# A change to a kernel

A Trainium2 kernel in raw Bass for eight cores. Each change is traced through the code before it is run; then its result is given, and at the end why.

## The inputs

From the reference program:

~~~python
D_MODEL = 1024
BATCH = 1
SEQ = 512
DEPTH = 1
RMS_EPS = 1e-6
N_MOD = 6
POOL_WINDOWS = (2, 4, 8, 16)
POOL_WIDTH = D_MODEL // 2
POOL_GROUP = POOL_WIDTH // len(POOL_WINDOWS)
MLA_HEADS = 8
QK_NOPE = D_MODEL // 16
QK_ROPE = D_MODEL // 32
V_HEAD = D_MODEL // 16
Q_LORA = D_MODEL // 4
KV_LORA = D_MODEL // 8
ROPE_THETA = 10000.0
Q_BLOCK = 128
MLA_WIDTH = MLA_HEADS * V_HEAD
IN_WIDTH = POOL_WIDTH + Q_LORA + KV_LORA + QK_ROPE + 2 * D_MODEL
PEER_HEADS = 8
PEER_KEYS = 128
PEER_EXPERTS = PEER_KEYS * PEER_KEYS
PEER_QUERY = 256
PEER_TOPK = 16
PEER_CHUNK = 128
kernel_name = "hybrid_pool_mla_peer_block"
_drawn_inputs = setup_inputs
def setup_inputs(seed: int = 0) -> dict:
    key = jax.random.key(seed)
    ks = jax.random.split(key, 24)
    L, D = DEPTH, D_MODEL
    def nrm(k, shape, scale):
        return jax.random.normal(k, shape, jnp.float32) * scale
    def gain(k, shape):
        return 1.0 + nrm(k, shape, 0.01)
    return {
        "x": nrm(ks[0], (BATCH, SEQ, D), 1.0),
        "c": nrm(ks[1], (BATCH, D), 1.0),
        "w_ada": nrm(ks[2], (L, D, N_MOD * D), 0.5 * D ** -0.5),
        "b_ada": nrm(ks[3], (L, N_MOD * D), 0.01),
        "g_pre1": gain(ks[4], (L, D)),
        "g_post1": gain(ks[5], (L, D)),
        "w_in": nrm(ks[6], (L, D, IN_WIDTH), D ** -0.5),
        "w_pool_group": nrm(ks[7], (L, len(POOL_WINDOWS), POOL_GROUP, POOL_GROUP), POOL_GROUP ** -0.5),
        "pool_scale": 1.0 + nrm(ks[8], (L, POOL_WIDTH), 0.1),
        "w_pool_o": nrm(ks[9], (L, POOL_WIDTH, D), POOL_WIDTH ** -0.5),
        "g_q_lat": gain(ks[10], (L, Q_LORA)),
        "w_q_up": nrm(ks[11], (L, Q_LORA, MLA_HEADS * (QK_NOPE + QK_ROPE)), Q_LORA ** -0.5),
        "g_kv_lat": gain(ks[12], (L, KV_LORA)),
        "w_kv_up": nrm(ks[13], (L, KV_LORA, MLA_HEADS * (QK_NOPE + V_HEAD)), KV_LORA ** -0.5),
        "w_mla_o": nrm(ks[14], (L, MLA_WIDTH, D), MLA_WIDTH ** -0.5),
        "w_out": nrm(ks[15], (L, D, D), D ** -0.5),
        "g_pre2": gain(ks[16], (L, D)),
        "g_post2": gain(ks[17], (L, D)),
        "w_query": nrm(ks[18], (L, D, PEER_HEADS * PEER_QUERY), D ** -0.5),
        "sub_keys1": nrm(ks[19], (L, PEER_HEADS, PEER_KEYS, PEER_QUERY // 2), (PEER_QUERY // 2) ** -0.5),
        "sub_keys2": nrm(ks[20], (L, PEER_HEADS, PEER_KEYS, PEER_QUERY // 2), (PEER_QUERY // 2) ** -0.5),
        "expert_u": nrm(ks[21], (L, PEER_EXPERTS, D), D ** -0.5),
        "expert_v": nrm(ks[22], (L, PEER_EXPERTS, D), 0.1),
    }
def setup_inputs(seed=0):
    import zlib
    import numpy as np
    out = dict(_drawn_inputs(seed))
    spreads = {}
    factors = {'g_pre1': 3.284, 'g_post1': 3.279, 'g_q_lat': 8.0, 'g_kv_lat': 6.67, 'g_post2': 8.0}
    for name, (base, spread) in spreads.items():
        noise = np.random.default_rng([zlib.crc32(name.encode()), seed]).standard_normal(out[name].shape)
        drawn = base * np.exp(spread * noise) if base else spread * noise
        out[name] = __import__('jax').numpy.asarray(drawn.astype(out[name].dtype))
    for name, factor in factors.items():
        out[name] = (out[name] * factor).astype(out[name].dtype)
    return out
~~~

## The kernel

This version passes the check below. Parts that the changes do not touch are left out, as marked.

~~~python
from contextlib import ExitStack
import concourse.bass as bass
from concourse import mybir
F32 = mybir.dt.float32
U32 = mybir.dt.uint32
ALU = mybir.AluOpType
ACT = mybir.ActivationFunctionType
AX_X = mybir.AxisListType.X
CORES = 8
P = 128
SEQ, D = 512, 1024
TOK = SEQ // CORES
ND = D // P
HALF = 512
POOL_G = 4
PAST = 16
WIN = PAST + TOK
Q_LORA, KV_LORA, ROPE = 256, 128, 32
KVR = KV_LORA + ROPE
LATW = KVR + Q_LORA
HEADS, NOPE, VH = 8, 64, 64
QK = NOPE + ROPE
PAIRS = HEADS // 2
KCH = SEQ // P
SM_SCALE = float(QK) ** -0.5
EPS = 1e-6
RH, TOPK, KEYS = 8, 16, 128
RPAIRS = RH // 2
SLOTS = RPAIRS * TOPK
NEG = -3.0e38
KH = 2
W_POOL = 0
W_GATE = W_POOL + KH
W_PO = W_GATE + 2 * 2 * KH
W_MO = W_PO + 2
W_OUT = W_MO + 2
W_QUERY = W_OUT + 2 * KH
N_W = W_QUERY + RPAIRS * KH
RING = 8
SHIFT1, SCALE1, GATE1, SHIFT2, SCALE2, GATE2 = range(6)
CHUNKS = [(SCALE1, 0), (SHIFT1, 0), (SCALE1, 1), (SHIFT1, 1)]
CHUNKS += [(vec, half) for vec in (GATE1, SHIFT2, SCALE2, GATE2) for half in range(2)]
N_A = KH * len(CHUNKS)
A_ROWS = KH * 4
A_LAST = N_A - 2 * KH
STREAM = [("A", i) for i in range(A_ROWS)] + [("W", 0), ("W", 1)]
X_AFTER = (("A", 3), ("A", 5))
TABLES_AFTER = ("A", A_ROWS - 1)
STREAM += [("A", i) for i in range(A_ROWS, A_ROWS + 4)] + [("W", i) for i in range(W_GATE, W_GATE + 4)]
for _i in range(4, 8, 2):
    STREAM += [("A", A_ROWS + _i + _j) for _j in range(2)] + [("W", W_GATE + _i + _j) for _j in range(2)]
STREAM += [("W", i) for i in range(W_PO, W_QUERY)]
STREAM += [("A", i) for i in range(A_ROWS + W_PO - W_GATE, A_LAST)]
STREAM += [("W", i) for i in range(W_QUERY, N_W)]
STREAM += [("A", i) for i in range(A_LAST, N_A)]
PLACE = {block: j for j, block in enumerate(STREAM)}
assert len(PLACE) == N_W + N_A
GAINS = (GATE1, SCALE2, GATE2)
ROWS_BANK = (4, 5, 4, 6)
GAIN_BANK = (7, None, 5, 1)
Q_AT = 192
NB = 8
TAB = {}
TABW = 0
for _name, _n in (("wq", 2 * HEADS * P), ("rope_k", 2 * KCH * ROPE), ("wgr", POOL_G * P), ("wv", HEADS * VH),
                  ("band", POOL_G * TOK), ("gkv", KV_LORA), ("rope_q", TOK), ("psc", POOL_G), ("gq", 2), ("place", 1)):
    TAB[_name] = slice(TABW, TABW + _n)
    TABW += _n
KEEPW = 2 * P + TOPK
ROWW = SEQ + 3 * D
LATE_ADA = (6, 9, 12, 15)
assert len(LATE_ADA) == N_A - A_LAST
NWD = 4
def build(nc, xa_in, xw_in, x_rows, cg_in, b_ada, wstream, lat_w, tab_in, k_upT, keep_in, row_in, keys, expert_uv, out):
    base = (nc.sbuf_base + 31) // 32 * 32
    ctx = ExitStack()
    with ctx:
        def sem(name):
            return ctx.enter_context(nc.semaphore(name))
        def at(name, kb, shape, dt=F32):
            return nc.alloc_sbuf_tensor_at(name, shape, dt, offset=base + int(kb * 1024))
        bank = [ctx.enter_context(nc.psum_tensor(f"bank{i}", [P, HALF], F32)) for i in range(8)]
# ... lines 83 to 109 left out
        kvbias = at("kvbias", 83, [P, KVR])
        xpool = at("xpool", 84, [WIN, HALF])
        mx = at("mx", 86, [P, POOL_G, TOK])
        ypT = at("ypT", 87, [P, POOL_G, TOK])
# ... lines 114 to 116 left out
        rq = at("rq", 90, [P, TOK])
        shift_bc = at("shift_bc", 90.5, [P, ND, P])
        sqw = at("sqw", 96.5, [P, ND, WIN])
        rtmp = at("rtmp", 96.5, [P, 2, KCH, ROPE])
        sqk = at("sqk", 97.5, [P, KV_LORA])
        rxw = at("rxw", 99, [P, WIN])
        csm = at("csm", 100.5, [P, 3, ND])
        mcol = at("mcol", 100.59375, [P, 2, ND])
        nmax = at("nmax", 100.71875, [P, PAIRS])
        rsum = at("rsum", 100.75, [P, PAIRS])
        rinv = at("rinv", 100.78125, [P, PAIRS])
        rrow = at("rrow", 100.8125, [P, KCH])
        kss = at("kss", 100.84375, [P, KCH])
        stat = at("stat", 100.875, [P, 8])
        eps = at("eps", 100.90625, [P, 1])
        SSZ, SSH, SSY, SPARE = 0, 1, 2, 3
        ring = at("ring", 101, [P, RING, 4, HALF])
        mod = at("mod", 165, [P, 6, D])
        sg = at("sg", 165, [P, 2, HALF])
        rows = at("rows", 189, [1, ROWW])
        token = rows[:, 0:SEQ]
        gains = rows[:, SEQ:ROWW].rearrange("p (i n) -> p i n", i=3)
        h = at("h", 203, [P, HALF])
        ones = at("ones", 205, [P, P])
        keep = at("keep", 205.5, [P, KEEPW])
        ident = keep[:, 0:P]
        fold = keep[:, P:2 * P]
        iota = keep[:, 2 * P:KEEPW]
        raw = at("raw", 0, [P, NB, 2, D])
        key_sb = at("key_sb", 64, [P, 2 * RH, KEYS])
        wd = at("wd", 72, [P, NWD, TOK])
        actv = at("actv", 73, [P, SLOTS])
        gel = at("gel", 73.25, [P, SLOTS])
        wg = at("wg", 73.5, [P, SLOTS])
        top_v = at("top_v", 73.75, [P, 2, TOPK])
        top_i = at("top_i", 73.875, [P, 2, TOPK], U32)
        top_if = at("top_if", 74, [P, 2, TOPK])
        best_v = at("best_v", 74.125, [P, TOPK])
        best_c = at("best_c", 74.1875, [P, TOPK], U32)
        best_ab = at("best_ab", 74.25, [P, 2, TOPK], U32)
        best_abf = at("best_abf", 74.375, [P, 2, TOPK])
        picks = at("picks", 74.5, [P, 2, TOPK])
        gexp = at("gexp", 74.625, [P, 2, TOPK])
        gsum = at("gsum", 74.75, [P, 2])
        gate = at("gate", 74.8125, [P, 2, TOPK])
        eidx = at("eidx", 75, [P, RPAIRS, TOPK], U32)
        last_idx = at("last_idx", 75.5, [P, 2], U32)
        junk = at("junk", 76, [P, HALF])
        xn2 = at("xn2", 78, [P, HALF])
        xn2d = at("xn2d", 80, [P, 2, HALF])
        mT = at("mT", 84, [P, 4, 2, TOK])
        xn2T = at("xn2T", 86, [P, 4, 2, TOK])
        sc = at("sc", 90.5, [P, RPAIRS, 2, KEYS])
        qT = at("qT", 94.5, [P, 2, 2, TOK])
        sc2 = at("sc2", 95.5, [P, 2, KEYS])
        cand = at("cand", 96.5, [P, 2, TOPK, TOPK])
        qrow = at("qrow", 98.5, [P, 2 * KEYS])
        cand2 = at("cand2", 99.5, [P, TOPK * TOPK])
        s_c = sem("c_loaded")
        s_xw = sem("x_window_loaded")
        s_x = [sem(f"x_loaded{i}") for i in range(2)]
        s_bias = sem("bias_loaded")
# ... lines 179 to 247 left out
        s_mT = sem("mT_ready")
        s_sq = sem("row_squares_summed")
        s_ss = sem("row_squares_folded")
        s_h1 = sem("h_updated")
        s_xn2 = sem("x2_normed")
        s_xtr = sem("x2_transposed")
        s_xT = sem("x2T_ready")
        s_dupp = sem("x2_doubled_psum")
        s_dup = sem("x2_doubled")
        s_qrow = sem("query_rows")
        s_qtr = sem("query_transposed")
        s_qT = sem("query_ready")
        s_scr = sem("scores_psum")
        s_sc = sem("scores_ready")
        s_eidx = sem("experts_picked")
        s_bv = sem("picks_shifted")
        s_ge = sem("picks_exp")
        s_gate = sem("gates_ready")
        s_last_v = sem("last_v_gathered")
        s_got = [sem(f"expert_gathered{i}") for i in range(NB)]
        s_dot = sem("expert_dot")
        s_gelu = sem("expert_gelu")
        s_wg = sem("expert_gated")
        s_wd = sem("expert_weight")
        s_y = sem("expert_added")
        s_fin = sem("out_ready")
        s_out = [sem(f"out_stored{i}") for i in range(2)]
        s_chain = sem("dve_chain")
        halves = [slice(c * HALF, (c + 1) * HALF) for c in range(2)]
        tiles = [slice(e * TOK, (e + 1) * TOK) for e in range(2)]
        block = ctx.enter_context(nc.Block())
        def ring_ready(kind, b):
            j = PLACE[kind, b]
            return s_ring[j % RING], 16 * (j // RING + 1)
        def ring_slot(kind, b):
            return PLACE[kind, b] % RING
        def multiplied(b):
            return s_wused, b + 1
        @block.sync
        def _(sp):
            for j, (kind, b) in enumerate(STREAM):
                if j >= RING:
                    k0, b0 = STREAM[j - RING]
                    sp.wait_ge(s_ada if k0 == "A" else s_wused, b0 + 1)
                sp.dma_start(ring[:, j % RING, :, :], wstream[j].rearrange("p (k n) -> p k n", k=4)
                             ).then_inc(s_ring[j % RING], 16)
                if j == 0:
                    sp.dma_start(xw[:], xw_in).then_inc(s_xw, 16)
                if (kind, b) in X_AFTER:
                    i = X_AFTER.index((kind, b))
                    k = slice(4 * i, 4 * i + 4)
                    sp.dma_start(xa[:, k, :], xa_in[:, k, :]).then_inc(s_x[i], 16)
                    sp.dma_start(latw[:, k, :], lat_w[:, k, :]).then_inc(s_lat_w[i], 16)
                if (kind, b) == TABLES_AFTER:
                    sp.dma_start(tab[:], tab_in).then_inc(s_tab, 16)
                    sp.dma_start(wkT[:], k_upT).then_inc(s_wk, 16)
                    sp.dma_start(keep[:], keep_in).then_inc(s_keep, 16)
                    sp.dma_start(rows[:], row_in).then_inc(s_rows, 16)
                if (kind, b) == ("A", A_ROWS + 5):
                    sp.dma_start(h[:], x_rows).then_inc(s_row, 16)
                if (kind, b) == ("A", A_LAST - 1):
                    sp.wait_ge(s_ctxp, 1)
                    sp.dma_start(key_sb[:], keys).then_inc(s_keys, 16)
            sp.wait_ge(s_fin, 1)
            sp.dma_start(out[:, 0:HALF // 2], h[:, 0:HALF // 2]).then_inc(s_out[0], 16)
            sp.wait_ge(s_out[0], 16)
            sp.wait_ge(s_out[1], 16)
        @block.gpsimd
        def _(pool):
            nc.gpsimd.memset(mod[:, 0:2, :], 0.0).then_inc(s_init, 1)
            nc.gpsimd.memset(ones[:], 1.0).then_inc(s_init, 1)
            nc.gpsimd.memset(mod[:, 2:6, :], 0.0).then_inc(s_init, 1)
            nc.gpsimd.memset(eps[:], EPS).then_inc(s_init, 1)
            for half in range(2):
                for k in range(4 * half, 4 * half + 4):
                    if k == 0:
                        continue
                    pool.wait_ge(s_sqx, k + 1)
                    if k >= 2:
                        pool.wait_ge(s_sqs, k - 1)
                    nc.gpsimd.tensor_tensor(sqx[:, 0, :], sqx[:, 0, :], sqx[:, k, :], ALU.add).then_inc(s_sqs, 1)
                pool.wait_ge(s_modc, 2 * half + 2)
                for k in range(4 * half, 4 * half + 4):
                    nc.gpsimd.tensor_copy(shift_bc[:, k, :], mcol[:, 1, k:k + 1].to_broadcast([P, P])).then_inc(s_sbc, 1)
            for n in range(SLOTS):
                p, k = divmod(n, TOPK)
                if k == 0:
                    pool.wait_ge(s_eidx, p + 1)
                if n >= NB:
                    pool.wait_ge(s_y, n - NB + 1)
                if n < SLOTS - 1:
                    index = bass.IndirectOffsetOnAxis(ap=eidx[:, p, k:k + 1], axis=0)
                    nc.gpsimd.indirect_dma_start(raw[:, n % NB].rearrange("p a d -> p (a d)"), None, expert_uv, index
                                                 ).then_inc(s_got[n % NB], 16)
                    continue
                pool.wait_ge(s_eidx, RPAIRS + 1)
                for i, loaded in enumerate((s_got[n % NB], s_last_v)):
                    index = bass.IndirectOffsetOnAxis(ap=last_idx[:, i:i + 1], axis=0)
                    nc.gpsimd.indirect_dma_start(raw[:, n % NB, i, :], None,
                                                 expert_uv.rearrange("e (i d) -> (e i) d", i=2), index).then_inc(loaded, 16)
        @block.scalar
        def _(act):
            a = nc.scalar
            a.dma_start(csm[:, 0:2, :], cg_in).then_inc(s_c, 16)
            act.wait_ge(s_init, 1)
            a.dma_start(mod[0:1, 0:2, :], b_ada[0:2, :].unsqueeze(0)).then_inc(s_bias, 16)
            act.wait_ge(s_c, 16)
            a.activation(csm[:, 2, :], csm[:, 0, :], ACT.Sigmoid).then_inc(s_sig_c, 1)
            act.wait_ge(s_init, 3)
            a.dma_start(mod[0:1, 2:6, :], b_ada[2:6, :].unsqueeze(0)).then_inc(s_bias_rows, 16)
            act.wait_ge(s_xw, 16)
            a.activation(sqw[:], xw[:], ACT.Square).then_inc(s_sqw, 1)
            act.wait_ge(s_var, 1)
            a.activation(rxw[:], rxw[:], ACT.Sqrt).then_inc(s_std, 1)
            for kh in range(KH):
                act.wait_ge(s_x[kh], 16)
                for k in range(4 * kh, 4 * kh + 4):
                    a.activation(sqx[:, k, :], xa[:, k, :], ACT.Square).then_inc(s_sqx, 1)
                act.wait_ge(s_modc, 2 * kh + 1)
                for k in range(4 * kh, 4 * kh + 4):
# ... lines 368 to 373 left out
            act.wait_ge(s_qraw, 1)
            a.activation(sqq[:], qlT[:], ACT.Square).then_inc(s_qsq, 1)
            for i in range(KCH):
                act.wait_ge(s_lat, i + 1)
                if i:
                    act.wait_ge(s_kss, i)
                a.activation(sqk[:], lat[:, i, 0:KV_LORA], ACT.Square, accum_out=kss[:, i:i + 1]).then_inc(s_kss, 1)
            act.wait_ge(s_var, 3)
            a.activation(kss[:], kss[:], ACT.Sqrt).then_inc(s_std, 1)
# ... lines 383 to 412 left out
            a.activation(mT[:], bank[1][:].rearrange("p (k e t) -> p k e t", k=4, e=2), ACT.Copy).then_inc(s_mT, 1)
            def squares(rows, col):
                a.activation(junk[:], rows, ACT.Square, accum_out=stat[:, col:col + 1]).then_inc(s_sq, 1)
            def sqrt_table():
                a.activation(stat[:, SPARE:SPARE + 1], eps[:], ACT.Sqrt)
            def root(col, n):
                act.wait_ge(s_ss, n)
                a.activation(stat[:, col:col + 1], bank[7][:, 0:1], ACT.Sqrt, bias=eps[:], scale=1.0 / D
                             ).then_inc(s_std, 1)
# ... lines 422 to 426 left out
            act.wait_ge(s_h1, 1)
            act.wait_ge(s_sq, 1)
            squares(h[:], SSH)
            root(SSH, 2)
# ... lines 431 to 445 left out
            def picks_exp(p):
                act.wait_ge(s_bv, p + 1)
                a.activation(gexp[:, 1, :], gexp[:, 0, :], ACT.Exp).then_inc(s_ge, 1)
            query(0)
            for e in range(2):
                act.wait_ge(s_dupp, e + 1)
                a.activation(xn2d[:, e, :], bank[6 if e == 0 else 1][:], ACT.Copy).then_inc(s_dup, 1)
            query(1)
            picks_exp(0)
            query(2)
            query(3)
            for n in range(SLOTS):
                p, k = divmod(n, TOPK)
                col = slice(n, n + 1)
                act.wait_ge(s_dot, n + 1)
                a.activation(gel[:, col], actv[:, col], ACT.Gelu_apprx_tanh).then_inc(s_gelu, 1)
                act.wait_ge(s_gelu, n + 1)
                if k == 0:
                    act.wait_ge(s_gate, p + 1)
                a.activation(wg[:, col], gate[:, p % 2, k:k + 1], ACT.Copy, scale=gel[:, col]).then_inc(s_wg, 1)
                act.wait_ge(s_wg, n + 1)
                if n >= NWD:
                    act.wait_ge(s_y, n - NWD + 1)
                a.activation(wd[:, n % NWD, :], fold[:, 0:TOK], ACT.Copy, scale=wg[:, col]).then_inc(s_wd, 1)
                if k == 3 and p + 1 < RPAIRS:
                    picks_exp(p + 1)
            sqrt_table()
            act.wait_ge(s_y, SLOTS)
            act.wait_ge(s_sq, 2)
            squares(bank[0][:], SSY)
            root(SSY, 3)
            act.wait_ge(s_fin, 2)
            a.dma_start(out[:, HALF // 2:], h[:, HALF // 2:]).then_inc(s_out[1], 16)
        @block.vector
        def _(dve):
            v = nc.vector
            count = [0]
            def link(ins):
                count[0] += 1
                ins.then_inc(s_chain, 1)
                dve.wait_ge(s_chain, count[0])
            def scaled(o, rows, r, g):
                return v.scalar_tensor_tensor(o, rows, r, g, ALU.mult, ALU.mult)
            def mean(o, sums, n):
                v.tensor_scalar(o, sums, 1.0 / n, EPS, ALU.mult, ALU.add).then_inc(s_var, 1)
            def ada_block(i):
                q, kh = divmod(i, KH)
                vec, half = CHUNKS[q]
                m = mod[:, vec, halves[half]]
                dve.wait_ge(*ring_ready("A", i))
                for k in range(4):
                    last = v.scalar_tensor_tensor(m, ring[:, ring_slot("A", i), k, :],
                                                  csm[:, 2, 4 * kh + k:4 * kh + k + 1], m, ALU.mult, ALU.add)
                    if k < 3:
                        link(last)
                last.then_inc(s_ada, 1)
                dve.wait_ge(s_ada, i + 1)
            def ada_columns(q):
                dve.wait_ge(s_adc, q + 1)
                vec, half = CHUNKS[q]
                cols = slice(4 * half, 4 * half + 4)
                if vec == SCALE1:
                    v.scalar_tensor_tensor(mcol[:, 0, cols], bank[7][:, 0:4], 1.0, csm[:, 1, cols], ALU.add, ALU.mult
                                           ).then_inc(s_modc, 1)
                else:
                    v.tensor_copy(mcol[:, 1, cols], bank[7][:, 0:4]).then_inc(s_modc, 1)
            def ada_rows(vec):
                n = (GATE1, SHIFT2, SCALE2, GATE2).index(vec)
                dve.wait_ge(s_adp, n + 1)
                m, s = mod[:, vec, 0:HALF], bank[ROWS_BANK[n]][:]
                if vec == SHIFT2:
                    last = v.tensor_copy(m, s)
                else:
                    link(v.tensor_copy(m, bank[GAIN_BANK[n]][:]))
                    last = v.scalar_tensor_tensor(m, s, 1.0 if vec == SCALE2 else 0.0, m, ALU.add, ALU.mult)
                last.then_inc(s_mod, 1)
# ... lines 522 to 534 left out
            def normed(k):
                v.tensor_scalar(xw[:, k, :], xw[:, k, :], mcol[:, 0, k:k + 1], mcol[:, 1, k:k + 1],
                                ALU.mult, ALU.add).then_inc(s_xn, 1)
            for half in range(2):
                if half:
# ... lines 540 to 557 left out
            for i in range(KCH):
                dve.wait_ge(s_kvp, i + 1)
                v.scalar_tensor_tensor(lat[:, i, :], bank[2 + i][:, 0:KVR], rrow[:, i:i + 1], kvbias[:],
                                       ALU.mult, ALU.add).then_inc(s_lat, 1)
            dve.wait_ge(s_tab, 16)
            dve.wait_ge(s_qsum, 1)
# ... lines 564 to 566 left out
            HR = ROPE // 2
# ... lines 568 to 581 left out
            four = [t.unsqueeze(2).to_broadcast([P, KCH, 4, ROPE]) for t in (rtmp[:, 0], rtmp[:, 1])]
            v.tensor_tensor(kr4[:], four[0], four[1], ALU.add).then_inc(s_kr4, 1)
            dve.wait_ge(s_bias_rows, 16)
            ada_block(8)
            dve.wait_ge(s_qup, 1)
            rot = [NOPE, P]
            v.scalar_tensor_tensor(qh[rot[0]:rot[1]], bank[4][rot[0]:rot[1], :].rearrange("p (h t) -> p h t", h=HEADS),
                                   SM_SCALE, rope_q_sb[rot[0]:rot[1], :].unsqueeze(1).to_broadcast([P - NOPE, HEADS, TOK]),
                                   ALU.mult, ALU.mult).then_inc(s_qrot, 1)
            dve.wait_ge(s_krtr, 1)
            v.tensor_copy(krT[NOPE:P, :], bank[3][NOPE:P, :]).then_inc(s_krT, 1)
# ... lines 593 to 597 left out
            for p in range(PAIRS):
                dve.wait_ge(s_att, p + 1)
                link(v.tensor_tensor(bank[2 + p][:], bank[2 + p][:], mask[:], ALU.add))
                v.tensor_reduce(nmax[:, p:p + 1], bank[2 + p][:], AX_X, ALU.max, negate=True).then_inc(s_max, 1)
            for p in range(PAIRS):
                dve.wait_ge(s_exp, p + 1)
                link(v.reciprocal(rinv[:, p:p + 1], rsum[:, p:p + 1]))
                v.tensor_scalar(pr[:, p, :], pr[:, p, :], rinv[:, p:p + 1], None, ALU.mult).then_inc(s_pn, 1)
            for p in (1, 3):
                dve.wait_ge(s_ptr, p + 1)
# ... lines 608 to 618 left out
            dve.wait_ge(s_sg, 2)
            v.tensor_tensor(sg[:, 0, :], bank[2][:], sg[:, 0, :], ALU.mult).then_inc(s_ma, 1)
            dve.wait_ge(*multiplied(W_MO + 1))
            link(v.tensor_tensor(sg[:, 1, :], bank[3][:], sg[:, 1, :], ALU.mult))
            dve.wait_ge(s_ma, 1)
            v.tensor_tensor(sg[:, 0, :], sg[:, 0, :], sg[:, 1, :], ALU.add).then_inc(s_mg, 1)
            ada_rows(SHIFT2)
            dve.wait_ge(s_mod, 2)
            def rstd_rows(col, n):
                r = stat[:, col:col + 1]
                dve.wait_ge(s_std, n)
                link(v.reciprocal(r, r))
                return r
            link(scaled(xn2[:], bank[2][:], rstd_rows(SSZ, 5), mod[:, GATE1, 0:HALF]))
            dve.wait_ge(s_row, 16)
            v.tensor_tensor(h[:], h[:], xn2[:], ALU.add).then_inc(s_h1, 1)
            for i in range(16, A_LAST):
                ada_block(i)
# ... lines 637 to 639 left out
            link(scaled(xn2[:], h[:], rstd_rows(SSH, 6), mod[:, SCALE2, 0:HALF]))
            v.tensor_tensor(xn2[:], xn2[:], mod[:, SHIFT2, 0:HALF], ALU.add).then_inc(s_xn2, 1)
            def top16(pieces):
                for vals, idx, src, rest in pieces:
# ... lines 644 to 655 left out
            def spread(t, dim):
                return t.unsqueeze(dim).to_broadcast([P, TOPK, TOPK])
            def spread2(t, dim):
                return t.unsqueeze(dim).to_broadcast([P, 2, TOPK, TOPK])
            def route(p):
                dve.wait_ge(s_sc, p + 1)
                top16([(top_v[:, s, :], top_i[:, s, :], sc[:, p, s, :], sc2[:, s, :]) for s in range(2)])
                v.tensor_copy(top_if[:], top_i[:])
                sums = cand[:, 0, :, :]
                link(v.tensor_tensor(sums, spread(top_v[:, 0, :], 2), spread(top_v[:, 1, :], 1), ALU.add))
                top16([(best_v, best_c, sums.rearrange("p a b -> p (a b)"), cand2[:])])
                if p:
                    dve.wait_ge(s_ge, p)
                v.tensor_tensor(gexp[:, 0, :], best_v[:], best_v[:, 0:1].to_broadcast([P, TOPK]), ALU.subtract
                                ).then_inc(s_bv, 1)
                v.tensor_scalar(best_ab[:, 0, :], best_c[:], 4, None, ALU.logical_shift_right)
                link(v.tensor_scalar(best_ab[:, 1, :], best_c[:], TOPK - 1, None, ALU.bitwise_and))
                link(v.tensor_copy(best_abf[:], best_ab[:]))
                for s in range(2):
                    last = v.tensor_tensor(cand[:, s], spread(best_abf[:, s, :], 2), spread(iota, 1), ALU.is_equal)
                link(last)
                for s in range(2):
                    last = v.tensor_tensor(cand[:, s], cand[:, s], spread(top_if[:, s, :], 1), ALU.mult)
                link(last)
                link(v.tensor_reduce(picks[:].rearrange("p s k -> p (s k)"), cand[:].rearrange("p s k a -> p (s k) a"),
                                     AX_X, ALU.add))
                v.scalar_tensor_tensor(eidx[:, p, :], picks[:, 0, :], float(KEYS), picks[:, 1, :], ALU.mult, ALU.add
                                       ).then_inc(s_eidx, 1)
                if p == RPAIRS - 1:
                    dve.wait_ge(s_eidx, RPAIRS)
                    last_pick = eidx[:, p, TOPK - 1:TOPK]
                    v.tensor_scalar(last_idx[:, 0:1], last_pick, 2.0, None, ALU.mult)
                    v.tensor_scalar(last_idx[:, 1:2], last_pick, 2.0, 1.0, ALU.mult, ALU.add).then_inc(s_eidx, 1)
            def gates(p):
                dve.wait_ge(s_ge, p + 1)
                link(v.tensor_reduce(gsum[:, 0:1], gexp[:, 1, :], AX_X, ALU.add))
                link(v.reciprocal(gsum[:, 1:2], gsum[:, 0:1]))
                if p >= 2:
                    dve.wait_ge(s_wg, TOPK * (p - 1))
                v.tensor_scalar(gate[:, p % 2, :], gexp[:, 1, :], gsum[:, 1:2], None, ALU.mult).then_inc(s_gate, 1)
            route(0)
            gates(0)
            dve.wait_ge(s_dup, 2)
            for n in range(SLOTS):
                p, k = divmod(n, TOPK)
                dve.wait_ge(s_got[n % NB], 16 * (n // NB + 1))
                v.scalar_tensor_tensor(raw[:, n % NB, 0, :], raw[:, n % NB, 0, :], 1.0,
                                       xn2d[:].rearrange("p e n -> p (e n)"), ALU.mult, ALU.mult,
                                       accum_out=actv[:, n:n + 1]).then_inc(s_dot, 1)
                if n in LATE_ADA:
                    ada_block(A_LAST + LATE_ADA.index(n))
                if n == LATE_ADA[-1] + 4:
                    ada_rows(GATE2)
                if k == 2 and p + 1 < RPAIRS:
                    route(p + 1)
                if k == 5 and p + 1 < RPAIRS:
                    gates(p + 1)
            dve.wait_ge(s_mod, 4)
            dve.wait_ge(s_sq, 3)
            v.tensor_tensor(xn2[:], bank[0][:], mod[:, GATE2, 0:HALF], ALU.mult)
            r = rstd_rows(SSY, 7)
            for i in range(2):
                cols = slice(i * HALF // 2, (i + 1) * HALF // 2)
                v.scalar_tensor_tensor(h[:, cols], xn2[:, cols], r, h[:, cols], ALU.mult, ALU.add).then_inc(s_fin, 1)
        @block.tensor
        def _(pe):
            def matmul(o, l, r, first, last):
                return nc.tensor.matmul(o, l, r, start=bool(first), stop=bool(last))
            def weights(b):
                pe.wait_ge(*ring_ready("W", b))
                return ring[:, ring_slot("W", b), :, :]
            pe.wait_ge(s_init, 2)
            pe.wait_ge(s_sqw, 1)
            for k in range(ND):
                last = matmul(bank[1][:, 0:WIN], ones[:], sqw[:, k, :], k == 0, k == ND - 1)
            last.then_inc(s_wss, 1)
            def ada_sum_columns(q):
                pe.wait_ge(s_ada, KH * (q + 1))
                if q:
                    pe.wait_ge(s_modc, q)
                vec, half = CHUNKS[q]
                for k in range(4):
                    col = half * HALF + k * P
                    last = matmul(bank[7][:, k:k + 1], mod[:, vec, col:col + P], ones[:, 0:1], True, True)
                last.then_inc(s_adc, 1)
            def ada_sum_rows(n):
                vec = (GATE1, SHIFT2, SCALE2, GATE2)[n]
                pe.wait_ge(s_ada, A_ROWS + 4 * (n + 1))
                if GAIN_BANK[n]:
                    pe.wait_ge(s_rows, 16)
                    for e in range(2):
                        matmul(bank[GAIN_BANK[n]][tiles[e], :], ones[0:1, 0:TOK], gains[:, GAINS.index(vec), halves[e]],
                               True, True)
                for e in range(2):
                    last = matmul(bank[ROWS_BANK[n]][tiles[e], :], ones[:, 0:TOK], mod[:, vec, halves[e]], True, True)
                last.then_inc(s_adp, 1)
            def beside(o, l, r, clears, last):
                return nc.tensor.matmul(o, l, r, start=bool(clears), stop=bool(last), skip_group_check=True)
            def latents(k):
                pe.wait_ge(s_xs, k + 1)
                for i in range(KCH):
                    last = beside(bank[2 + i][:, 0:KVR], xa[:, k, i * P:(i + 1) * P], latw[:, k, 0:KVR], k == 0, k == ND - 1)
                    if k == ND - 1:
                        last.then_inc(s_kvp, 1)
            def q_latents(k):
                pe.wait_ge(s_xn, k + 1)
                for i in range(2):
                    last = beside(bank[2 + i][:, Q_AT:Q_AT + TOK], latw[:, k, KVR + i * P:KVR + (i + 1) * P],
                                  xw[:, k, PAST:WIN], False, k == ND - 1)
                if k == ND - 1:
                    last.then_inc(s_qp, 1)
            def kv_bias(k):
                pe.wait_ge(s_sbc, k + 1)
                last = matmul(bank[1][:, 0:KVR], shift_bc[:, k, :], latw[:, k, 0:KVR], k == 0, k == ND - 1)
                if k == ND - 1:
                    last.then_inc(s_kvb, 1)
# ... lines 772 to 790 left out
            def packed(lhsT, b, o, k0, first, final):
                w = [weights(b), weights(b + 1)]
                for j in range(4):
                    for e in range(2):
                        last = matmul(o[tiles[e], :], lhsT(k0 + j), w[e][:, j, :], first and j == 0, final and j == 3)
                        if j == 3:
                            last.then_inc(s_wused, 1)
            def gate_half(g, kh):
                if kh == 0:
                    pe.wait_ge(*((s_var, 2) if g == 0 else (s_kvbias, 1)))
                packed(lambda k: xw[:, k, PAST:WIN], W_GATE + 4 * g + 2 * kh, bank[g], 4 * kh, kh == 0, kh == 1)
            pe.wait_ge(s_modc, 4)
# ... lines 803 to 806 left out
            def pool_half(kh):
                w = weights(W_POOL + kh)
                for j in range(4):
                    last = matmul(bank[6][0:WIN, :], xw[:, 4 * kh + j, :], w[:, j, :], kh + j == 0, kh and j == 3)
                last.then_inc(s_wused, 1)
# ... lines 812 to 834 left out
            pe.wait_ge(s_var, 4)
            matmul(bank[7][:], ones[0:1, :], token, True, True).then_inc(s_keypos, 1)
            def score_rope(p, first, final):
                return matmul(bank[2 + p][:], qh[NOPE:P, 2 * p:2 * p + 2, :], krT[NOPE:P, :], first, final)
            def score_latent(p, first, final):
                return matmul(bank[2 + p][:], qa[:, 2 * p:2 * p + 2, :], kvT[:], first, final)
# ... lines 841 to 846 left out
            for p in range(3):
                score_latent(p, False, True).then_inc(s_att, 1)
            score_rope(3, True, False)
            score_latent(3, False, True).then_inc(s_att, 1)
            gate_half(0, 0)
            for p in range(PAIRS):
# ... lines 853 to 883 left out
            def turn(rows, o, n, signal):
                for k in range(n):
                    last = nc.tensor.transpose(o[:, k * P:(k + 1) * P], rows[:, k * P:(k + 1) * P], ident)
                last.then_inc(signal, 1)
# ... lines 888 to 890 left out
            for kh in range(KH):
                packed(lambda k: mT[:, k % 4, k // 4, :], W_OUT + 2 * kh, bank[2], 4 * kh, kh == 0, kh == 1)
            def fold_squares(col, n):
                pe.wait_ge(s_sq, n)
                matmul(bank[7][:, 0:1], fold, stat[:, col:col + 1], True, True).then_inc(s_ss, 1)
            fold_squares(SSZ, 1)
            fold_squares(SSH, 2)
            pe.wait_ge(s_mod, 2)
            ada_sum_rows(2)
            pe.wait_ge(s_xn2, 1)
            turn(xn2[:], bank[3], 4, s_xtr)
            for e in range(2):
                matmul(bank[6 if e == 0 else 1][:], fold[tiles[e], :], xn2[tiles[e], :], True, True).then_inc(s_dupp, 1)
            pe.wait_ge(s_xT, 1)
            for p in range(RPAIRS):
                if p >= 2:
                    pe.wait_ge(s_qrow, p - 1)
                for kh in range(KH):
                    w = weights(W_QUERY + KH * p + kh)
                    for j in range(4):
                        for e in range(2):
                            last = matmul(bank[2 + p % 2][tiles[e], 0:2 * KEYS], xn2T[:, j, kh, :],
                                          w[:, j, e * 2 * KEYS:(e + 1) * 2 * KEYS], kh + j == 0, kh and j == 3)
                    last.then_inc(s_wused, 1)
                pe.wait_ge(s_qrow, p + 1)
                if p:
                    pe.wait_ge(s_qT, p)
                else:
                    pe.wait_ge(s_mod, 3)
                turn(qrow, bank[4], 2, s_qtr)
                pe.wait_ge(s_qT, p + 1)
                if p:
                    pe.wait_ge(s_sc, p)
                else:
                    pe.wait_ge(s_keys, 16)
                for s in range(2):
                    for e in range(2):
                        last = matmul(bank[5][tiles[e], s * KEYS:(s + 1) * KEYS], qT[:, s, e, :],
                                      key_sb[:, s * RH + 2 * p + e, :], True, True)
                last.then_inc(s_scr, 1)
            def expert(n):
                pe.wait_ge(s_wd, n + 1)
                pe.wait_ge(*((s_last_v, 16) if n == SLOTS - 1 else (s_got[n % NB], 16 * (n // NB + 1))))
                for e in range(2):
                    last = matmul(bank[0][tiles[e], :], wd[:, n % NWD, :], raw[:, n % NB, 1, halves[e]],
                                  n == 0, n == SLOTS - 1)
                last.then_inc(s_y, 1)
            for n in range(SLOTS):
                expert(n)
                if n == LATE_ADA[-1] + 2:
                    ada_sum_rows(3)
            fold_squares(SSY, 3)
def kernel(**inputs):
    import numpy as np
    import concourse.bacc as bacc
    from concourse.bass_utils import run_bass_kernel_spmd
    a = {k: np.ascontiguousarray(v) for k, v in inputs.items()}
    f = np.float32
    def blocks(w):
        rows, cols = w.shape
        b = w.reshape(rows // HALF, 4, P, cols // HALF, HALF).transpose(3, 0, 2, 1, 4)
        return b.reshape(cols // HALF, rows // HALF, P, 4 * HALF)
    w_in = a["w_in"][0]
    KV0 = HALF + Q_LORA
    KR0 = KV0 + KV_LORA
    G0 = KR0 + ROPE
    def stream():
        ada = blocks(a["w_ada"][0])
        modulation = np.concatenate([ada[2 * vec + half] for vec, half in CHUNKS])
        gates = blocks(w_in[:, G0:])
        parts = [blocks(w_in[:, 0:HALF])[0]]
        for g in range(2):
            parts += list(gates[2 * g:2 * g + 2].transpose(1, 0, 2, 3))
        parts += list(blocks(a["w_pool_o"][0])) + list(blocks(a["w_mla_o"][0]))
        parts += list(blocks(a["w_out"][0]).transpose(1, 0, 2, 3)) + list(blocks(a["w_query"][0]))
        weights = np.concatenate(parts)
        return np.stack([(modulation if kind == "A" else weights)[i] for kind, i in STREAM])
    def swapped(w):
        return np.concatenate([w[..., ROPE // 2:], w[..., :ROPE // 2]], -1)
    def chunks(w):
        return w.reshape(-1, P, w.shape[-1]).transpose(1, 0, 2)
    lat_w = chunks(np.concatenate([w_in[:, KV0:G0], w_in[:, HALF:KV0]], -1))
    qu = a["w_q_up"][0].reshape(Q_LORA, HEADS, QK)
    q_up = np.concatenate([qu, swapped(qu[..., NOPE:])], -1).reshape(2, P, HEADS, P).transpose(1, 0, 2, 3)
    kvu = a["w_kv_up"][0].reshape(KV_LORA, HEADS, NOPE + VH)
    inv = f(1) / (f(10000.0) ** (np.arange(0, ROPE, 2, dtype=f) / f(ROPE)))
    ang = np.arange(SEQ, dtype=f)[:, None] * inv[None, :].astype(f)
    cos, sin = np.cos(ang).astype(f), np.sin(ang).astype(f)
    cos, sin = np.concatenate([cos, cos], 1), np.concatenate([-sin, sin], 1)
    def band(first):
        b = np.zeros((WIN, POOL_G, TOK), f)
        for g, w in enumerate((2, 4, 8, 16)):
            for t in range(TOK):
                n = min(first + t + 1, w)
                b[PAST + t - n + 1:PAST + t + 1, g, t] = f(1) / f(n)
                b[PAST + t, g, t] -= f(1)
        return b
# ... lines 988 to 990 left out
    fold = np.tile(np.eye(TOK, dtype=f), (2, 2))
# ... lines 992 to 1025 left out
    for core in range(CORES):
# ... lines 1027 to 1031 left out
    for name in order:
        v = in_maps[0][f"in_{name}"]
        args.append(nc.dram_tensor(f"in_{name}", v.shape, mybir.dt.from_np(v.dtype), kind="ExternalInput").ap())
    args.append(nc.dram_tensor("out_0", (P, HALF), F32, kind="ExternalOutput").ap())
# ... lines 1036 to 1040 left out
~~~

## The check

Each version is built for the chip and then run in the instruction-level simulator with its race detector on. The run must end, and the outputs must be finite and agree with the reference within bounds. A version can fail by a data race, a semaphore race, a deadlock, NaN or inf, wrong values, a read of memory that it has not written, or a refusal by the build. The simulator fills memory that was never written with NaN and refuses most reads of bytes that still belong to an earlier tile.

## Change 1, to the kernel above

~~~diff
--- before.py
+++ after.py
@@ -60,6 +60,10 @@
 GAIN_BANK = (7, None, 5, 1)
 Q_AT = 192
 NB = 8
+TAIL = 3
+FULL = SLOTS - TAIL
+LAST = SLOTS - 1
+QUARTER = HALF // 2
 TAB = {}
 TABW = 0
 for _name, _n in (("wq", 2 * HEADS * P), ("rope_k", 2 * KCH * ROPE), ("wgr", POOL_G * P), ("wv", HEADS * VH),
@@ -129,7 +133,7 @@
         kss = at("kss", 100.84375, [P, KCH])
         stat = at("stat", 100.875, [P, 8])
         eps = at("eps", 100.90625, [P, 1])
-        SSZ, SSH, SSY, SPARE = 0, 1, 2, 3
+        SSZ, SSH, SSY, SPARE = 0, 1, 2, 4
         ring = at("ring", 101, [P, RING, 4, HALF])
         mod = at("mod", 165, [P, 6, D])
         sg = at("sg", 165, [P, 2, HALF])
@@ -160,7 +164,8 @@
         gsum = at("gsum", 74.75, [P, 2])
         gate = at("gate", 74.8125, [P, 2, TOPK])
         eidx = at("eidx", 75, [P, RPAIRS, TOPK], U32)
-        last_idx = at("last_idx", 75.5, [P, 2], U32)
+        last_idx = at("last_idx", 75.5, [P, 2, TAIL], U32)
+        quarter_idx = at("quarter_idx", 75.53125, [P, 4], U32)
         junk = at("junk", 76, [P, HALF])
         xn2 = at("xn2", 78, [P, HALF])
         xn2d = at("xn2d", 80, [P, 2, HALF])
@@ -263,7 +268,10 @@
         s_bv = sem("picks_shifted")
         s_ge = sem("picks_exp")
         s_gate = sem("gates_ready")
-        s_last_v = sem("last_v_gathered")
+        s_last_u = [sem(f"last_u_gathered{i}") for i in range(TAIL)]
+        s_last_v = [sem(f"last_v_gathered{i}") for i in range(TAIL - 1)]
+        s_quarter = [sem(f"last_v_columns_gathered{i}") for i in range(2)]
+        s_y_part = sem("first_columns_added")
         s_got = [sem(f"expert_gathered{i}") for i in range(NB)]
         s_dot = sem("expert_dot")
         s_gelu = sem("expert_gelu")
@@ -329,22 +337,33 @@
                 pool.wait_ge(s_modc, 2 * half + 2)
                 for k in range(4 * half, 4 * half + 4):
                     nc.gpsimd.tensor_copy(shift_bc[:, k, :], mcol[:, 1, k:k + 1].to_broadcast([P, P])).then_inc(s_sbc, 1)
-            for n in range(SLOTS):
+            for n in range(FULL):
                 p, k = divmod(n, TOPK)
                 if k == 0:
                     pool.wait_ge(s_eidx, p + 1)
                 if n >= NB:
                     pool.wait_ge(s_y, n - NB + 1)
-                if n < SLOTS - 1:
-                    index = bass.IndirectOffsetOnAxis(ap=eidx[:, p, k:k + 1], axis=0)
-                    nc.gpsimd.indirect_dma_start(raw[:, n % NB].rearrange("p a d -> p (a d)"), None, expert_uv, index
-                                                 ).then_inc(s_got[n % NB], 16)
-                    continue
-                pool.wait_ge(s_eidx, RPAIRS + 1)
-                for i, loaded in enumerate((s_got[n % NB], s_last_v)):
-                    index = bass.IndirectOffsetOnAxis(ap=last_idx[:, i:i + 1], axis=0)
-                    nc.gpsimd.indirect_dma_start(raw[:, n % NB, i, :], None,
-                                                 expert_uv.rearrange("e (i d) -> (e i) d", i=2), index).then_inc(loaded, 16)
+                index = bass.IndirectOffsetOnAxis(ap=eidx[:, p, k:k + 1], axis=0)
+                nc.gpsimd.indirect_dma_start(raw[:, n % NB].rearrange("p a d -> p (a d)"), None, expert_uv, index
+                                             ).then_inc(s_got[n % NB], 16)
+            pool.wait_ge(s_eidx, RPAIRS + 1)
+            uv_rows = expert_uv.rearrange("e (i d) -> (e i) d", i=2)
+            for t in range(TAIL):
+                n = FULL + t
+                pool.wait_ge(s_y, n - NB + 1)
+                index = bass.IndirectOffsetOnAxis(ap=last_idx[:, 0, t:t + 1], axis=0)
+                nc.gpsimd.indirect_dma_start(raw[:, n % NB, 0, :], None, uv_rows, index).then_inc(s_last_u[t], 16)
+            for t in range(TAIL - 1):
+                n = FULL + t
+                index = bass.IndirectOffsetOnAxis(ap=last_idx[:, 1, t:t + 1], axis=0)
+                nc.gpsimd.indirect_dma_start(raw[:, n % NB, 1, :], None, uv_rows, index).then_inc(s_last_v[t], 16)
+            quarter_rows = expert_uv.rearrange("e (i d) -> (e i) d", i=8)
+            for part in range(2):
+                for e in range(2):
+                    q = 2 * e + part
+                    index = bass.IndirectOffsetOnAxis(ap=quarter_idx[:, q:q + 1], axis=0)
+                    nc.gpsimd.indirect_dma_start(raw[:, LAST % NB, 1, q * QUARTER:(q + 1) * QUARTER], None, quarter_rows,
+                                                 index).then_inc(s_quarter[part], 16)
         @block.scalar
         def _(act):
             a = nc.scalar
@@ -470,9 +489,14 @@
                 if k == 3 and p + 1 < RPAIRS:
                     picks_exp(p + 1)
             sqrt_table()
-            act.wait_ge(s_y, SLOTS)
             act.wait_ge(s_sq, 2)
-            squares(bank[0][:], SSY)
+            for part in range(2):
+                act.wait_ge(*((s_y_part, 1) if part == 0 else (s_y, SLOTS)))
+                cols = slice(part * QUARTER, (part + 1) * QUARTER)
+                if part:
+                    act.wait_ge(s_sq, 3)
+                a.activation(junk[:, cols], bank[0][:, cols], ACT.Square, accum_out=stat[:, SSY + part:SSY + part + 1]
+                             ).then_inc(s_sq, 1)
             root(SSY, 3)
             act.wait_ge(s_fin, 2)
             a.dma_start(out[:, HALF // 2:], h[:, HALF // 2:]).then_inc(s_out[1], 16)
@@ -683,9 +707,13 @@
                                        ).then_inc(s_eidx, 1)
                 if p == RPAIRS - 1:
                     dve.wait_ge(s_eidx, RPAIRS)
-                    last_pick = eidx[:, p, TOPK - 1:TOPK]
-                    v.tensor_scalar(last_idx[:, 0:1], last_pick, 2.0, None, ALU.mult)
-                    v.tensor_scalar(last_idx[:, 1:2], last_pick, 2.0, 1.0, ALU.mult, ALU.add).then_inc(s_eidx, 1)
+                    last_picks = eidx[:, p, TOPK - TAIL:TOPK]
+                    v.tensor_scalar(last_idx[:, 0, :], last_picks, 2.0, None, ALU.mult)
+                    v.tensor_scalar(last_idx[:, 1, :], last_picks, 2.0, 1.0, ALU.mult, ALU.add)
+                    for q in range(4):
+                        last = v.tensor_scalar(quarter_idx[:, q:q + 1], eidx[:, p, TOPK - 1:TOPK], 8.0, 4.0 + q,
+                                               ALU.mult, ALU.add)
+                    last.then_inc(s_eidx, 1)
             def gates(p):
                 dve.wait_ge(s_ge, p + 1)
                 link(v.tensor_reduce(gsum[:, 0:1], gexp[:, 1, :], AX_X, ALU.add))
@@ -698,7 +726,7 @@
             dve.wait_ge(s_dup, 2)
             for n in range(SLOTS):
                 p, k = divmod(n, TOPK)
-                dve.wait_ge(s_got[n % NB], 16 * (n // NB + 1))
+                dve.wait_ge(*((s_got[n % NB], 16 * (n // NB + 1)) if n < FULL else (s_last_u[n - FULL], 16)))
                 v.scalar_tensor_tensor(raw[:, n % NB, 0, :], raw[:, n % NB, 0, :], 1.0,
                                        xn2d[:].rearrange("p e n -> p (e n)"), ALU.mult, ALU.mult,
                                        accum_out=actv[:, n:n + 1]).then_inc(s_dot, 1)
@@ -711,8 +739,10 @@
                 if k == 5 and p + 1 < RPAIRS:
                     gates(p + 1)
             dve.wait_ge(s_mod, 4)
-            dve.wait_ge(s_sq, 3)
-            v.tensor_tensor(xn2[:], bank[0][:], mod[:, GATE2, 0:HALF], ALU.mult)
+            for part in range(2):
+                dve.wait_ge(s_sq, 3 + part)
+                cols = slice(part * QUARTER, (part + 1) * QUARTER)
+                v.tensor_tensor(xn2[:, cols], bank[0][:, cols], mod[:, GATE2, cols], ALU.mult)
             r = rstd_rows(SSY, 7)
             for i in range(2):
                 cols = slice(i * HALF // 2, (i + 1) * HALF // 2)
@@ -930,16 +960,26 @@
                 last.then_inc(s_scr, 1)
             def expert(n):
                 pe.wait_ge(s_wd, n + 1)
-                pe.wait_ge(*((s_last_v, 16) if n == SLOTS - 1 else (s_got[n % NB], 16 * (n // NB + 1))))
+                pe.wait_ge(*((s_got[n % NB], 16 * (n // NB + 1)) if n < FULL else (s_last_v[n - FULL], 16)))
                 for e in range(2):
-                    last = matmul(bank[0][tiles[e], :], wd[:, n % NWD, :], raw[:, n % NB, 1, halves[e]],
-                                  n == 0, n == SLOTS - 1)
+                    last = beside(bank[0][tiles[e], :], wd[:, n % NWD, :], raw[:, n % NB, 1, halves[e]], n == 0, False)
                 last.then_inc(s_y, 1)
-            for n in range(SLOTS):
+            for n in range(LAST):
                 expert(n)
                 if n == LATE_ADA[-1] + 2:
                     ada_sum_rows(3)
-            fold_squares(SSY, 3)
+            pe.wait_ge(s_wd, SLOTS)
+            for part in range(2):
+                pe.wait_ge(s_quarter[part], 32)
+                for e in range(2):
+                    q = 2 * e + part
+                    last = beside(bank[0][tiles[e], part * QUARTER:(part + 1) * QUARTER], wd[:, LAST % NWD, :],
+                                  raw[:, LAST % NB, 1, q * QUARTER:(q + 1) * QUARTER], False, True)
+                last.then_inc(s_y_part if part == 0 else s_y, 1)
+            for part in range(2):
+                pe.wait_ge(s_sq, 3 + part)
+                last = matmul(bank[7][:, 0:1], fold, stat[:, SSY + part:SSY + part + 1], part == 0, part == 1)
+            last.then_inc(s_ss, 1)
 def kernel(**inputs):
     import numpy as np
     import concourse.bacc as bacc
~~~

### Trace

1. The diff, in order.
- Constants: `TAIL = 3`, `FULL = 61`, `LAST = 63`, `QUARTER = 256`.
- `SPARE` moves from column 3 to column 4 of `stat`.
- `last_idx` grows to `[P, 2, TAIL]`; `quarter_idx` `[P, 4]` is added at 75.53125.
- Semaphores: `s_last_u` (3), `s_last_v` (2), `s_quarter` (2), `s_y_part`.
- Pool: slots 0 to 60 are gathered whole; 61 to 63 get u rows, 61 and 62 get v rows, 63 gets v in four column pieces.
- ACT: the squares of `bank[0]` are split into two 256-column halves, in `stat` columns 2 and 3.
- DVE: index arithmetic for the tail, new dot waits, and `xn2` made in two halves.
- PE: `expert` uses `beside`, the last expert is split by columns, and the final fold sums two columns into `bank[7][:, 0:1]`.

2. SBUF addresses. `last_idx` starts at byte 77312 and takes 2*3*4 = 24 bytes, ending at 77336. `quarter_idx` starts at 77344 and ends at 77360. `junk` starts at 77824, and `eidx` ends at 76800 + 256 = 77056. No overlap. `stat` has 8 columns; `SSY + 1` = 3 is free because the dummy root now writes column 4.

3. Index arithmetic. `expert_uv` rows hold 2048 floats, u then v. With `i=2`, 2e is u and 2e + 1 is v. With `i=8`, a piece is 256 floats, and v begins at piece 4, so 8e + 4 + q is v columns 256q to 256q + 255. Destination `q * QUARTER` matches. The largest value is 16383*8 + 7 = 131071, below 2^24, so the fp32 arithmetic stays exact. `last_picks` covers k = 13, 14, 15, which are n = 61, 62, 63.

4. Who writes the indices before Pool reads them? DVE waits `s_eidx` 4 and writes `last_idx` and then `quarter_idx` for q = 0..3; only q = 3 signals, making 5. Pool waits `RPAIRS + 1` = 5. The Trainium skill describes VectorE's queue as strict FIFO, with a pipeline flush after each operation, so the earlier index writes precede the signalled one. Closed.

5. Slot reuse. n = 60 is slot 4, waiting `s_y` 53. n = 61, 62, 63 are slots 5, 6, 7, waiting `s_y` 54, 55, 56. `s_y` 54 means expert 53 is complete, which followed its dot through `s_dot`, `s_gelu`, `s_wg` and `s_wd`. The v gathers follow these waits in Pool's program, so their slots are free too. Each `s_last_u` and `s_last_v` has a single DMA and a wait of 16. `s_quarter[part]` has two DMAs and a wait of 32, the total, so no partial set of completions can satisfy it.

6. Can the tail deadlock? Pool needs expert 55 before gather u63; expert 55 depends only on gathers up to 55. Dot 61 needs `s_last_u[0]`, and expert 61 needs `s_last_v[0]` and `s_wd` 62. ACT's `wd` for n = 63 waits `s_y` 60. No wait points backward.

7. Counts. `s_y` is 63 after expert 62 and 64 after part 1. `s_sq` is 2 before the tail, then 3 and 4. `s_ss` is 2, then 3 for `root(SSY, 3)`. `s_std` reaches 7 as before. The fold reads column 2 after `s_sq` 3 and column 3 after `s_sq` 4; `root` overwrites column 2 only after both matmuls. Sums over both halves give the row's sum of squares.

8. Accumulation bits on `bank[0]`. n = 0 starts on partitions 0 to 63 and on 64 to 127, different quadrants. Every later matmul has start false, and the two column parts add where bits are set. The values are right, and `skip_group_check=True` covers the changed stop flags.

9. PSUM access around the split. PE issues, for part 0, two matmuls into `bank[0][.., 0:256]`, the second signalling `s_y_part`. For part 1 it waits only `pe.wait_ge(s_quarter[part], 32)` and writes `bank[0][.., 256:512]`. ACT at part 0 waits `s_y_part` 1 and reads `bank[0][:, 0:256]`. Does anything order that ACT read against PE's part 1 write? PE's waits between them are `s_quarter[1]` alone; `s_sq` 3 is waited only afterwards, in the fold loop. `s_quarter[1]` comes from Pool DMAs that depend on neither that ACT read nor `s_y_part`. So no order exists.

10. Are disjoint columns enough? A [P, 512] fp32 bank is 2 KiB, so both halves lie in one bank across all four quadrants. The Trainium skill's PSUM page says that two engines in one bank and quadrant at once collide, even at disjoint columns, and that the hardware neither arbitrates nor stalls. ACT's part 0 read spans 128 partitions; PE's part 1 writes each cover 64. The conflict is real whenever the second pair of gathers lands during ACT's read. The four gathers are issued back to back, so that closeness is the expected case.

11. DVE in the same bank. DVE waits `s_sq` 3 and reads `bank[0][:, 0:256]`. ACT part 1 waits `s_y` 64 and `s_sq` 3, then reads `bank[0][:, 256:512]`. Both can be released by the same `s_sq` increment, and neither waits for the other. This is a second collision, read against read, which that PSUM page also counts. PE's part 1 write is also unordered against DVE's part 0 read. Before the change, PE finished, ACT read after `s_y` 64, and DVE read after `s_sq` 3, so three engines took the bank in turn; the split removes that turn-taking.

12. Remaining places. `bank[7]`: PE writes the fold after earlier roots, and ACT reads after `s_ss` 3. `xn2` halves are disjoint, and the `h` update reads them after the link in `rstd_rows`. `junk` halves are disjoint on one engine. These close.

13. Weighing. Indices, slots, counts and arithmetic hold. The fault met first is PE's part 1 write into `bank[0]` unordered against ACT's part 0 read of that bank, followed by the ACT and DVE reads released together. The byte ranges are disjoint, so a detector that looked only at bytes would let it through; that is the remaining doubt. The forecast is a PSUM bank conflict reported as a data race.

Verdict before the run: it fails with a data race (chance of passing: 35 in 100).

### Result

The version failed with a data race.

~~~text
PsumBankConflict: PSUM bank conflict (core 0): Activation READ(bank0) and the earlier PE WRITE(bank0) both use PSUM bank 0, partitions 0-31, and nothing orders them: the earlier instruction is PE instruction #478 and engine Activation is only synchronized with PE instructions through #477.
Prior Instruction I-2597 :  PE Matmult wait:S[last_v_columns_gathered1]>=32 out=[dt.float32@bank0_set+256:[[512, 64], [1, 256]]] in=[dt.float32@raw_95_set+15616:[[16384, 128], [1, 256]], dt.float32@wd_97_set+192:[[256, 128], [1, 64]]] start_tensor_calc=False stop_tensor_calc=True tile_size=(128, 64) tile_position=(0, 0) 
Current Instruction I-1145 : ACT Activation wait:S[first_columns_added]>=1 out=[dt.float32@junk_115_set:[[512, 128], [1, 256]], dt.float32@stat_86_set+2:[[8, 128], [1, 1]]] in=[dt.float32@bank0_set:[[512, 128], [1, 256]], 0, 1, 0] func=ActivationFunctionType.Square  update:S[row_squares_summed]++1
~~~

## Trying a fix

Step 9 found this: PE #478 writes `bank[0]` from column 256 after only `s_quarter[1]` 32, while I-1145 reads column 0 onward, synchronized through #477. A repair can make all three engines take the bank in turn, DVE's part 0 read included.

~~~diff
--- before.py
+++ after.py
@@ -743,5 +743,7 @@
                 dve.wait_ge(s_sq, 3 + part)
                 cols = slice(part * QUARTER, (part + 1) * QUARTER)
-                v.tensor_tensor(xn2[:, cols], bank[0][:, cols], mod[:, GATE2, cols], ALU.mult)
+                gated = v.tensor_tensor(xn2[:, cols], bank[0][:, cols], mod[:, GATE2, cols], ALU.mult)
+                if part == 0:
+                    gated.then_inc(s_y_part, 1)
             r = rstd_rows(SSY, 7)
             for i in range(2):
@@ -972,4 +974,6 @@
             for part in range(2):
                 pe.wait_ge(s_quarter[part], 32)
+                if part:
+                    pe.wait_ge(s_y_part, 2)
                 for e in range(2):
                     q = 2 * e + part
~~~

PE's part 1 now follows DVE's part 0 read, which follows ACT's through `s_sq` 3; ACT's part 1 read follows `s_y` 64, and DVE's follows `s_sq` 4. DVE's increment of `s_y_part` comes after the ACT wait for 1, so the shared count is safe. No cycle appears, since DVE's part 0 needs only PE's part 0. The remaining risk is a second fault in the tail that the first one hid; it looks small. Chance of passing: 90 in 100.

The patched version passed the check.

The run passed, though not on a chip: the detector accepts PE, ACT and DVE taking `bank[0]` in turn. The two hunks were not run apart. The patch cures the fault and gives up overlapping PE's part 1 write with the part 0 reads. ACT's square and DVE's product may still precede the last gathers' landing. The forecast's "needs only PE's part 0" is false: DVE also waits for `s_mod` 4 and ACT's `s_sq` 3.

## Why change 1 failed

The rule that decides the case is on the Trainium skill's PSUM page: accesses by different engines have to be ordered per bank and 32-partition quadrant, not per address. Before the change, `act.wait_ge(s_y, SLOTS)` held ACT's one square behind PE's last matmul, and `dve.wait_ge(s_sq, 3)` held DVE behind that square.

A chip could be harmed too: the PSUM page measured collisions at disjoint columns, with wrong reads and an error status. That needs the accesses to overlap in time, and no run on a chip is shown.

The trace in hindsight. Steps 9 and 10 decided it, and both hold. Step 4 is thinly argued: the Trainium skill warns that VectorE's flush is no data-visibility fence, though the patched version passes with those index lines unchanged. Step 10's "closeness is the expected case" is a guess about timing.

The result settles step 13's doubt: the detector does not let disjoint bytes through when two engines use one PSUM bank and quadrant and nothing orders them. Step 11's collisions, ACT against DVE and PE against DVE, are not in the message, and no run shows them alone. The patched version orders both pairs. The steps that decided rest on no left-out line; the counts of `s_sq` and `s_std` before the tail, in step 7, rest in part on lines that are left out.

To carry over. When a PSUM result is split by columns so that a reader can start early, check that every later write by another engine into that bank and quadrant is ordered against the read, and likewise for any two readers on different engines.
